# A change to a kernel

A Trainium2 kernel in raw Bass. Each change is traced through the code before it is run; then its result is given, and at the end why.

## The inputs

From the reference program:

~~~python
D_MODEL = 1024
BATCH = 1
SEQ = 256
DEPTH = 2
D_MLSTM = D_MODEL
N_MLSTM_HEADS = 4
MLSTM_HEAD_DIM = D_MLSTM // N_MLSTM_HEADS
D_CONV = D_MODEL
N_CONV_GROUPS = 8
D_MIX = D_MLSTM + D_CONV
D_IN_PROJ = 2 * D_MLSTM + 2 * D_CONV
MLSTM_CONV_K = 4
CONFORMER_CONV_K = 31
CHUNK = 128
D_FF = 4 * D_MODEL
N_ADA = 6
EPS = 1e-6
DEPTH_2 = 1
MEM_LEN = 256
RMS_EPS = 1e-6
NEG_INF = -1e30
FORCE = 1e6
POOL_WINDOWS = (2, 4, 8, 16)
POOL_GROUPS = len(POOL_WINDOWS)
POOL_GROUP_DIM = D_MODEL // 8
POOL_WIDTH = POOL_GROUPS * POOL_GROUP_DIM
NSA_HEADS = 16
NSA_KV_HEADS = 4
NSA_GROUP = NSA_HEADS // NSA_KV_HEADS
HEAD_DIM = 64
NSA_WIDTH = NSA_HEADS * HEAD_DIM
KV_WIDTH = NSA_KV_HEADS * HEAD_DIM
CMP_LEN = 32
CMP_STRIDE = 16
SEL_BLOCK = 64
N_SELECT = 16
WINDOW = 512
NSA_Q_BLOCK = 64
X_HEADS = 4
X_HEAD_DIM = 128
X_WIDTH = X_HEADS * X_HEAD_DIM
N_BUCKETS = 32
MAX_DISTANCE = 128
PEER_HEADS = 8
N_KEYS = 128
N_EXPERTS = N_KEYS * N_KEYS
PEER_QDIM = 256
PEER_HALF = PEER_QDIM // 2
def setup_inputs(seed=0):
    out = dict(first_inputs(seed))
    for name, value in second_inputs(seed + 1).items():
        if name != "x":
            out[name + "_2"] = value
    return out
def setup_inputs(seed=0):
    import zlib
    import numpy as np
    out = dict(_drawn_inputs(seed))
    spreads = {}
    factors = {'b_conv_m': 5.224,
     'g_mh': 3.716,
     'b_dw': 3.966,
     'g_cn': 2.967,
     'b_cn': 8.0,
     'pe_k_2': 64.0,
     'g_mem_2': 8.0,
     'g_ffn_2': 5.874,
     'rel_bias_2': 3.061,
     'pool_scale_2': 3.895}
    for name, (base, spread) in spreads.items():
        noise = np.random.default_rng([zlib.crc32(name.encode()), seed]).standard_normal(out[name].shape)
        drawn = base * np.exp(spread * noise) if base else spread * noise
        out[name] = __import__('jax').numpy.asarray(drawn.astype(out[name].dtype))
    for name, factor in factors.items():
        out[name] = (out[name] * factor).astype(out[name].dtype)
    return out
~~~

## The kernel

This version passes the check below. Parts that the changes do not touch are left out, as marked.

~~~python
from contextlib import ExitStack
import concourse.bass as bass
import numpy as np
from concourse import mybir
ALU = mybir.AluOpType
ACT = mybir.ActivationFunctionType
AX = mybir.AxisListType
F32 = mybir.dt.float32
U32 = mybir.dt.uint32
P = 128
T = 256
D = 1024
CT = D // P
DEPTH = 2
H = 4
DH = 256
# ... lines 17 to 20 left out
EPS = 1e-6
# ... lines 22 to 30 left out
B_CONV_M, G_MH, B_DW, G_CN, B_CN = 80, 88, 96, 104, 112
W_DW, W_CONV = 120, 368
NPC = 400
NH, G, R, HD = 16, 4, 4, 64
# ... lines 35 to 84 left out
def job_columns(a, name, l, j):
# ... lines 86 to 98 left out
    base = name.rstrip("0123456789")
    j = int(name[len(base):])
    if base in ("pool", "qx", "gm"):
        c = {"pool": 0, "qx": QX0, "gm": GM0}[base] + 256 * j
        return a["w_in_2"][0][:, c:c + 256]
    if base in ("memk", "memv"):
        c = 512 * (base == "memv") + 256 * j
        return a["w_mem_kv_2"][0][:, c:c + 256]
    if base in ("pool_out", "x_out"):
# ... lines 108 to 160 left out
def build_program(nc, a, out):
    ctx = ExitStack()
    with ctx:
        def sb(name, shape, dt=F32):
            return ctx.enter_context(nc.sbuf_tensor(name, shape, dt))
        ring = sb("ring", [P, RING, SLOT])
        xT = sb("xT", [P, CT, T])
        hT = sb("hT", [P, CT, T])
        tmp = sb("tmp", [P, CT, T])
# ... lines 170 to 175 left out
        U = cut(8192).rearrange("p (c t) -> p c t", t=T)
        xc = cut(2048).rearrange("p (c t) -> p c t", t=T)
        qT = cut(2048).rearrange("p (c t) -> p c t", t=T)
        kT = cut(2048).rearrange("p (c t) -> p c t", t=T)
        vtok = cut(2048).rearrange("p (s e) -> p s e", s=2)
# ... lines 181 to 207 left out
        bias = [piece(26624, 2048).rearrange("p (h t) -> p h t", h=NH), piece(28672, 4096).rearrange("p (h t) -> p h t", h=NH)]
# ... lines 209 to 229 left out
        small = sb("small", [P, 3584])
        def small_piece(lo, n, rows=P):
            return small[0:rows, lo:lo + n]
# ... lines 233 to 240 left out
        ident = sb("ident", [P, P])
        ones = sb("ones", [P, P])
        eps_col = sb("eps_col", [P, 1])
        causal = sb("causal", [P, 2, T])
        wpg = small_piece(1504, 512).rearrange("p (g d) -> p g d", g=4)
        pick = small_piece(2048, 512).rearrange("p (h q) -> p h q", h=H)
# ... lines 247 to 249 left out
        gates = small_piece(3328, 256)
        vwide = sb("vwide", [P, T])
        vrow = vwide[0:64, :]
        to_row = sb("to_row", [P, CT, CT])
        fold = to_row[:, CT - 1, :]
        grow = wqkv.rearrange("p m c e -> p (m c e)")[0:H, 0:7 * T].rearrange("p (n t) -> p n t", t=T)
        fgr = grow[:, 0:3, :]
        lrow = grow[:, 3:7, :]
# ... lines 258 to 269 stand in the diff
        bgate = small_piece(448, 96).rearrange("p (s n) -> p s n", s=2)
        has = sb("has", [P, 1])
        cmpv = small_piece(384, 2 * NCMP).rearrange("p (g c) -> p g c", g=2)
        cmpk = small_piece(2560, G * NCMP).rearrange("p (g c) -> p g c", g=G)
        cmp_rows = small_piece(3072, P, 64)
        vc = small_piece(544, 256, NCMP).rearrange("p (g e) -> p g e", g=2)
        pcmp = small_piece(800, 120).rearrange("p (b r c) -> p b r c", b=2, r=R)
        pcmpT = small_piece(920, 512, NCMP).rearrange("p (r t) -> p r t", r=R)
        stat = small_piece(1432, 72).rearrange("p (b n m r) -> p b n m r", b=2, n=3, m=3)
# ... lines 279 to 281 left out
        top_v = small_piece(0, 64).rearrange("p (c k) -> p c k", k=TOPK)
        top_i = small_piece(256, 64).bitcast(U32).rearrange("p (c k) -> p c k", k=TOPK)
        top_f = small_piece(512, 64).rearrange("p (c k) -> p c k", k=TOPK)
        best = small_piece(768, 32).rearrange("p (c k) -> p c k", k=TOPK)
        pos = small_piece(896, 32).bitcast(U32).rearrange("p (c k) -> p c k", k=TOPK)
        half = small_piece(1024, 64).bitcast(U32).rearrange("p (c k) -> p c k", c=2)
        half_f = small_piece(1280, 64).rearrange("p (c k) -> p c k", c=2)
        part = small_piece(1536, 64).rearrange("p (c k) -> p c k", c=2)
# ... lines 290 to 295 stand in the diff
        bias_dram = nc.dram_tensor("bias_dram", (P, NH, 512), F32, kind="Internal").ap()
        pj = [ctx.enter_context(nc.psum_tensor(f"pj{i}", [P, 2, T], F32)) for i in range(2)]
        st = ctx.enter_context(nc.psum_tensor("st", [P, CT, T], F32))
        ms = [ctx.enter_context(nc.psum_tensor(f"ms{i}", [P, 2, T], F32)) for i in range(2)]
        sems = {}
        def sem(name):
            if name not in sems:
                sems[name] = ctx.enter_context(nc.semaphore(name))
            return sems[name]
# ... lines 305 to 333 left out
        def _(sp):
# ... lines 335 to 349 left out
            def load_layer(l):
                if l:
                    sp.wait_ge(sem("head_done"), H * l)
# ... lines 353 to 358 left out
                sp.dma_start(wvT, a["wvT"][l].rearrange("p (c d) -> p c d", d=DH)).then_inc(sem("wg_in"), 16)
# ... lines 360 to 374 left out
        def _(pool):
            nc.gpsimd.memset(ident[:, :], 0.0).then_inc(sem("pool_c"), 1)
            nc.gpsimd.memset(causal[:, :, :], 0.0).then_inc(sem("pool_c"), 1)
            nc.gpsimd.memset(pick[:, :, :], 0.0).then_inc(sem("pool_c"), 1)
            nc.gpsimd.memset(to_row[:, :, :], 0.0)
            nc.gpsimd.memset(bg[:, :], 0.0)
# ... lines 381 to 386 stand in the diff
                                    pattern=[[-1, P]], channel_multiplier=1)
            nc.gpsimd.affine_select(out=causal[:, :, :], in_=causal[:, :, :], compare_op=ALU.is_ge, fill=NEG, base=0,
# ... lines 389 to 394 stand in the diff
                                        pattern=[[-1, 2 * H]], channel_multiplier=1).then_inc(sem("pool_c"), 1)
            for n in range(4):
                i = nc.gpsimd.affine_select(out=pick[:, :, :], in_=pick[:, :, :], compare_op=ALU.not_equal, fill=1.0, base=-32 * n,
                                            pattern=[[-1, H], [0, P]], channel_multiplier=1)
                if n < 3:
# ... lines 400 to 404 left out
            nc.gpsimd.affine_select(out=has[:, :], in_=has[:, :], compare_op=ALU.is_ge, fill=0.0, base=-(CMP_LEN - 1),
                                    pattern=[[0, 1]], channel_multiplier=1)
# ... lines 407 to 415 left out
            pool.wait_ge(sem("head_done"), H * DEPTH)
# ... lines 417 to 422 left out
            pool.dma_start(bias_dram.rearrange("p h u -> h p u"), bias_w[0:NH, :].unsqueeze(1).broadcast_to([NH, P, 512])).then_inc(sem("bias_out"), 16)
            pool.wait_ge(sem("bias_out"), 16)
            for s in range(2):
                n = P * (s + 1)
                src = bass.AP(tensor=bias_dram.tensor, offset=255 - P * s, ap=[[NH * 512 - 1, P], [512, NH], [1, n]])
                pool.dma_start(bias[s], src).then_inc(sem("toeplitz_in"), 16)
# ... lines 429 to 459 left out
        def _(pe):
            bank = 0
            emptied = {"proj_drained": 0, "merge_drained": 0}
            emptied_at = []
            def take_bank(by="proj_drained", other=False):
                nonlocal bank
                if bank >= 2 and not other:
                    pe.wait_ge(sem(emptied_at[bank - 2][0]), emptied_at[bank - 2][1])
# ... lines 468 to 475 left out
            def row_of(lo, r, k):
                return pick[lo:lo + k, r, :]
# ... lines 478 to 483 left out
            def spread_x():
# ... lines 485 to 487 left out
                nc.tensor.matmul(ms[1][:, 0, :], ones[:, :], x_diag, start=True, stop=True).then_inc(sem("x_spread"), 1)
            def keep_awake(b, n):
                for _ in range(n):
                    nc.tensor.matmul(b, ones[:, :], causal[:, 0, :], start=True, stop=True)
            def norm_pair(n, mem=None):
# ... lines 493 to 502 left out
                nc.tensor.matmul(ms[0][:, 0, :], ones[:, :], y_diag, start=True, stop=True).then_inc(sem("y_spread"), 1)
# ... lines 504 to 565 left out
            for l in range(DEPTH):
# ... lines 567 to 581 left out
                drained = bank
                pe.wait_ge(sem("wqkv_in"), 16 * (l + 1))
                def heads_of(m, src, ready=None):
                    for h in range(H):
# ... lines 586 to 592 left out
                        i.then_inc(sem("qkv_made"), 1)
                for hp in range(2):
                    for s in range(2):
                        if s == 0:
                            pe.wait_ge(sem("proj_drained"), drained - 2 * (1 - hp))
# ... lines 598 to 603 left out
                        i.then_inc(sem("qkv_made"), 1)
# ... lines 605 to 614 left out
                pe.wait_ge(sem("proj_drained"), bank)
# ... lines 616 to 627 left out
                if l:
                    take_bank(other=True)
                    wide_tile(("w_in", l, 4), 1, st[:, 0:2, :])
                    b = take_bank()
                    for n in range(2):
                        mem_half("memk1", n, b)
# ... lines 634 to 651 stand in the diff
                            i = nc.tensor.matmul(ms[1][:, s, t0:T], kT[:, 2 * h + d, P * s:P * s + P], qT[:, 2 * h + d, t0:T],
                                                 start=(d == 0), stop=(d == 1))
                    i.then_inc(sem("scores_made"), 1)
                    z = ("w_in", l, 5 + h)
                    if h < 3:
# ... lines 657 to 666 stand in the diff
                                                 start=(s == 0), stop=(s == 1))
# ... lines 668 to 696 stand in the diff
                pe.wait_ge(sem("var_inverse"), 2 * l + 1)
                for h in range(H):
                    q = 32 * (h % 2)
                    i = nc.tensor.matmul(st[:, 2 * (h % 2) + h // 2, :], row_of(q, h // 2, 32), vwide[q:q + 32, :], start=True, stop=True)
                i.then_inc(sem("hm_spread"), 1)
# ... lines 702 to 708 stand in the diff
                        if j == 0 and half:
                            pe.wait_ge(sem("mix_ready"), CT * l + k - 7)
                        elif j == 0 and k % 2 == 0:
                            pe.wait_ge(sem("mlstm_ready"), 4 * l + k // 2 + 1)
                        i = nc.tensor.matmul(b[:, 0, :], w[:, k, :], U[:, 8 + k, :], start=(k == 0), stop=(k == 15))
                    if half:
                        i.then_inc(sem("slot_used"), 1)
                begun = [take_bank(), take_bank()]
# ... lines 717 to 725 stand in the diff
                    q = c // 2
                    i = nc.tensor.matmul(ms[0][32 * q:32 * q + 32, 0, :], to_rows(c % 2), tmp[:, c, :], start=(c % 2 == 0), stop=(c % 2 == 1))
                i.then_inc(sem("var_made"), 1)
                take_bank(other=True)
                begun.append(ms[1])
                out_half(2, begun[2], 0)
                pe.wait_ge(sem("var_inverse"), 2 * l + 2)
                for c in range(CT):
                    at = 2 * (c % 4) + c // 4
                    q = 32 * (at // 2)
                    i = nc.tensor.matmul(st[:, at, :], row_of(q, at % 2, 32), vwide[q:q + 32, :], start=True, stop=True)
# ... lines 737 to 748 left out
                for j in range(16):
# ... lines 750 to 762 left out
                    if j == 1:
                        pe.wait_ge(sem("proj_drained"), hidden)
# ... lines 765 to 771 left out
            def columns(name, src, by="proj_drained", k_tiles=CT, tiles=(0, 1), last=True):
# ... lines 773 to 904 left out
            def fill(name):
# ... lines 906 to 1017 left out
        def _(act):
            steps = 0
            def link(i):
                nonlocal steps
                steps += 1
                i.then_inc(sem("act_step"), 1)
                act.wait_ge(sem("act_step"), steps)
            norms = 0
            bank = 0
            qkv = 0
            stds = 1
            def std_x():
# ... lines 1030 to 1032 left out
                nc.scalar.activation(x_inv, x_pos, ACT.Sqrt, bias=eps_col[:, 0:1], scale=1.0 / D).then_inc(sem("x_std"), 1)
            def norm_pair(n):
                act.wait_ge(sem("sums_kept"), n + 1)
                nc.scalar.activation(y_inv, y_sum, ACT.Sqrt, bias=eps_col[:, 0:1], scale=1.0 / D).then_inc(sem("y_std"), 1)
# ... lines 1037 to 1044 left out
            for c in range(CT):
                nc.scalar.activation(tmp[:, c, :], xT[:, c, :], ACT.Square).then_inc(sem("x_squared"), 1)
# ... lines 1047 to 1049 left out
            nc.scalar.activation(x_rstd, ms[1][:, 0, :], ACT.Sqrt, bias=eps_col[:, 0:1], scale=1.0 / D).then_inc(sem("x_std"), 1)
            act.wait_ge(sem("params_in"), 16)
            def drain(dst, func, n=2, job=None, other=None):
                nonlocal bank, qkv
                if job:
                    act.wait_ge(sem("slot_used"), job_at[job] + 1)
                else:
                    qkv += 1
                    act.wait_ge(sem("qkv_made"), qkv)
                i = nc.scalar.activation(dst, (other or pj[bank % 2])[:, 0:n, :], func)
                i.then_inc(sem("proj_drained"), 1)
                bank += 1
                return i
            h_tiles = 0
            def finish_h(l, shift):
                nonlocal h_tiles
                for c in range(CT):
                    h_tiles += 1
                    act.wait_ge(sem("h_scaled"), h_tiles)
                    nc.scalar.activation(hT[:, c, :], hT[:, c, :], ACT.Identity, bias=modc[:, l, shift + c:shift + c + 1]).then_inc(sem("h_ready"), 1)
            def drain_y(l, which, c, job, other=None):
# ... lines 1071 to 1074 left out
                nc.scalar.activation(y[:, c, :], src, ACT.Copy, scale=mod_scale[:, l, which, c:c + 1]).then_inc(sem("y_kept"), 1)
                if c > 1:
                    act.wait_ge(sem("y_summed"), CT * n + c)
                nc.scalar.activation(y_sq if c else y_acc, src, ACT.Square).then_inc(sem("proj_drained"), 1)
                bank += 1
                act.wait_ge(sem("y_kept"), CT * n + c + 1)
                nc.scalar.activation(yg_sq if c else yg_acc, y[:, c, :], ACT.Square).then_inc(sem("y_squared"), 1)
            def drain_u(l, js, other=None):
                for j in js:
                    drain(U[:, 2 * j:2 * j + 2, :], ACT.Sigmoid if j >= 12 or 4 <= j < 8 else ACT.Copy, job=("w_in", l, j), other=other)
            def keep_mem(dst, name):
                act.wait_ge(sem("slot_used"), job_at[(name, 2, 0)] + 1)
                return nc.scalar.copy(dst, st[:, 0:2, :])
            for l in range(DEPTH):
                finish_h(l, 0)
                if l == 0:
                    nc.scalar.activation(gsum[:, 0:1], eps_col[:, :], ACT.Sigmoid)
                if l:
                    keep_mem(kxT[:, 0:2, :], "memk0")
# ... lines 1094 to 1101 stand in the diff
                    if h == 1:
                        drain_u(l, W_IN_ORDER[11:12])
                        act.wait_ge(sem("wvg_made"), l + 1)
                        nc.scalar.copy(wvg, ms[0][:, 0, 0:64]).then_inc(sem("wvg_kept"), 1)
                    if h:
                        drain(qT[:, 2 * h - 2:2 * h, :], ACT.Copy)
                drain(qT[:, 6:8, :], ACT.Copy)
                for h in range(H):
                    drain(kT[:, 2 * h:2 * h + 2, :], ACT.Copy)
                act.wait_ge(sem("gates_made"), l + 1)
                nc.scalar.activation(gates[:, :], ms[0][:, 0, :], ACT.Identity, bias=bg[:, 0:1]).then_inc(sem("gates_kept"), 1)
                act.wait_ge(sem("qkv_made"), 12 * (l + 1))
                act.wait_ge(sem("fg_moved"), l + 1)
                link(nc.scalar.activation(fgr[:, 0, :], ms[0][0:H, 1, :], ACT.Copy))
                link(nc.scalar.activation(fgr[:, 1, :], fgr[:, 0, :], ACT.Abs))
# ... lines 1117 to 1145 stand in the diff
                    act.wait_ge(sem("gn_centred"), 4 * l + b + 1)
                    nc.scalar.activation(tmp[:, 2 * b:2 * b + 2, :], U[:, 16 + 2 * b:18 + 2 * b, :], ACT.Square).then_inc(sem("gn_squared"), 1)
                act.wait_ge(sem("var_made"), 2 * l + 2)
                nc.scalar.activation(vwide[:, :], ms[0][:, 0, :], ACT.Sqrt, bias=eps_col[:, 0:1], scale=1.0 / P).then_inc(sem("var_std"), 1)
                for c in range(CT):
                    if c % 2 == 0:
                        act.wait_ge(sem("gn_scaled"), 4 * l + c // 2 + 1)
                    nc.scalar.activation(U[:, 16 + c, :], U[:, 16 + c, :], ACT.Silu, bias=pc[:, l, B_CN + c:B_CN + c + 1],
                                         scale=pc[:, l, G_CN + c:G_CN + c + 1]).then_inc(sem("mix_ready"), 1)
# ... lines 1155 to 1162 left out
                for j in range(16):
# ... lines 1164 to 1166 left out
                    nc.scalar.activation(link_dst, link_dst, ACT.Square).then_inc(sem("proj_drained"), 1)
                    bank += 1
                act.wait_ge(sem("mod_kept"), 4 if l == 0 else 5)
                for c in range(CT):
                    drain_y(l, 3, c, ("w_ff2", l, 2 * c + 1))
                    if l == 0 and c == 3:
# ... lines 1173 to 1175 left out
                        nc.scalar.activation(mstat[:, 1, :], mstat[:, 0, :], ACT.Sqrt, bias=eps_col[:, 0:1], scale=1.0 / D).then_inc(sem("mem_std"), 1)
# ... lines 1177 to 1182 left out
                    if l == DEPTH - 1 and c == 1:
                        act.wait_ge(sem("mem_turned"), 2)
                        nc.scalar.copy(bias_w[0:NH, 0:T], ms[1][0:NH, 0, :]).then_inc(sem("bias_rows"), 1)
                norm_pair(2 * l + 1)
            def drain2(dst, name, func=ACT.Copy, shape=None):
# ... lines 1188 to 1193 left out
                return nc.scalar.activation(dst, src, func).then_inc(sem("proj_drained"), 1)
# ... lines 1195 to 1197 left out
            def keep_keys(m, name):
# ... lines 1199 to 1203 left out
                i.then_inc(sem("proj_drained"), 1)
# ... lines 1205 to 1208 left out
            act.wait_ge(sem("proj_drained"), bank)
# ... lines 1210 to 1226 left out
            nc.scalar.copy(cmpv[:, :, :].rearrange("p g c -> p (g c)"), ms[0][:, 0, 32:32 + 2 * NCMP]).then_inc(sem("cmp_kept"), 1)
            drain2(qxT[:, 0:2, :], "qx0")
            act.wait_ge(sem("bgate_made"), 1)
            nc.scalar.activation(bgate[:, :, :].rearrange("p s n -> p (s n)"), pj[bank_of()][:, 0, 0:96], ACT.Sigmoid).then_inc(sem("proj_drained"), 1)
# ... lines 1231 to 1233 left out
            nc.scalar.copy(vc[:, :, :].rearrange("p g e -> p (g e)"), ms[1][0:NCMP, 1, :]).then_inc(sem("cmp_kept"), 1)
            turned = 0
            def keep_fill(name):
# ... lines 1237 to 1240 left out
                elif name == "mix":
                    for m in range(2):
# ... lines 1243 to 1246 left out
                        i.then_inc(sem("proj_drained"), 1)
                        bank += 1
                    act.wait_ge(sem("proj_drained"), bank)
# ... lines 1250 to 1254 left out
                else:
                    j = int(name[4:])
                    drain2(poolT[:, 2 * j:2 * j + 2, :], name)
                    if j == 1:
                        act.wait_ge(sem("proj_drained"), bank)
# ... lines 1260 to 1276 left out
            for u, (g, s) in enumerate(UNITS):
# ... lines 1278 to 1280 left out
                if g != "x":
                    turned += 1
                    act.wait_ge(sem("turned"), turned)
                    nc.scalar.copy(pcmpT[0:nb, :, :].rearrange("p r t -> p (r t)"), spare[0:nb, :]).then_inc(sem("spare_kept"), 1)
                for m in range(1 if g == "x" else 2):
                    for j in range(2 if g == "x" else s + 1):
# ... lines 1287 to 1289 left out
                        if g == "x" and j == 0:
                            nc.scalar.copy(dst, spare).then_inc(sem("spare_kept"), 1)
                            continue
                        nc.scalar.copy(dst, pj[bank_of()][:, :, :].rearrange("p a t -> p (a t)")).then_inc(sem("proj_drained"), 1)
                        bank += 1
                act.wait_ge(sem("spare_kept"), u + 1)
                act.wait_ge(sem("proj_drained"), bank)
# ... lines 1297 to 1307 left out
                i.then_inc(sem("proj_drained"), 1)
                bank += 1
                act.wait_ge(sem("proj_drained"), bank)
# ... lines 1311 to 1314 left out
            def keep_query(j):
                nonlocal bank
                act.wait_ge(sem("slot_used"), job_at[(f"peer_q{j}", 2, 0)] + 1)
                nc.scalar.copy(qpT[:, 2 * j:2 * j + 2, :], pj[bank_of()][:, :, :]).then_inc(sem("qp_kept"), 1)
                act.wait_ge(sem("qp_kept"), j + 2)
                act.sem_inc(sem("proj_drained"), 1)
                bank += 1
            def keep_scores(j):
                act.wait_ge(sem("sub_scores"), j + 2)
                nc.scalar.copy(s_sb[:, j].rearrange("p c t -> p (c t)"), ms[j % 2][:, :, :].rearrange("p a t -> p (a t)")).then_inc(sem("sub_scores_kept"), 1)
# ... lines 1325 to 1332 left out
            def diagonals(g):
                first, size = GROUPS[g]
                act.wait_ge(sem("wgt_ready"), g + 1)
                for m in range(first, first + size):
# ... lines 1337 to 1339 left out
                    nc.scalar.activation(diag[:, m % NDIAG, :], ident[:, :], ACT.Copy, scale=wgt[:, u, k:k + 1]).then_inc(sem("diag_ready"), 1)
            for s in range(2):
                act.wait_ge(sem("acc_made"), s + 1)
                link(nc.scalar.activation(h_tok[:, s, :], acc[:, s, :], ACT.Square, accum_out=mstat[:, 0, s:s + 1]))
                nc.scalar.activation(mstat[:, 1, s:s + 1], mstat[:, 0, s:s + 1], ACT.Sqrt, bias=eps_col[:, 0:1], scale=1.0 / D).then_inc(sem("row_std"), 1)
                if s:
                    gate_exp(0)
                for hf in range(2):
                    act.wait_ge(sem("tok_turned"), 2 * s + hf + 1)
                    nc.scalar.copy(hT[:, 4 * hf:4 * hf + 4, P * s:P * s + P], pj[bank_of()][:, :, :].rearrange("p a t -> p (a t)").rearrange("p (c t) -> p c t", t=P)).then_inc(sem("hp_ready"), 1)
                    act.wait_ge(sem("hp_ready"), 2 * s + hf + 1)
                    act.sem_inc(sem("proj_drained"), 1)
# ... lines 1352 to 1359 left out
                act.sem_inc(sem("proj_drained"), 1)
                bank += 1
                act.wait_ge(sem("sub_scores"), s + 1)
                nc.scalar.copy(s_sb[:, 0, 2 * s:2 * s + 2, :], ms[0][:, s, :].rearrange("p (q t) -> p q t", q=2)).then_inc(sem("sub_scores_kept"), 1)
            def final_std(s):
                act.wait_ge(sem("v_used"), (2 * PH - 1 + s) * TOPK)
                link(nc.scalar.activation(h_tok[:, s, :], acc[:, s, :], ACT.Square, accum_out=mstat[:, 0, s:s + 1]))
                nc.scalar.activation(mstat[:, 1, s:s + 1], mstat[:, 0, s:s + 1], ACT.Sqrt, bias=eps_col[:, 0:1], scale=1.0 / D).then_inc(sem("row_std"), 1)
# ... lines 1368 to 1390 left out
            nc.scalar.activation(mstat[:, 1, 1:2], mstat[:, 0, 1:2], ACT.Sqrt, bias=mstat[:, 1, 0:1], scale=1.0 / D).then_inc(sem("row_std"), 1)
        @block.vector
        def _(dve):
# ... lines 1394 to 1400 left out
            def link(i):
                dve.wait_ge(sem("dve_step"), count(i))
# ... lines 1403 to 1445 left out
            def norm_pair(n, then):
# ... lines 1447 to 1461 left out
                for c in range(CT):
                    dve.wait_ge(sem("dve_step"), scaled[c])
                    nc.vector.tensor_tensor(xT[:, c, :], xT[:, c, :], y[:, c, :], ALU.add).then_inc(sem("x_ready"), 1)
# ... lines 1465 to 1481 left out
            def long_conv(l, pair, taps=range(KC)):
# ... lines 1483 to 1487 left out
                dve.wait_ge(sem("proj_drained"), 60 * l + (2 * pair + 2 if pair < 3 else 16))
# ... lines 1489 to 1491 left out
            def short_conv(l):
                dve.wait_ge(sem("proj_drained"), 60 * l + 10)
# ... lines 1494 to 1497 left out
            def ada_tile(w, at=None):
                nonlocal ada_at
                at = ada_at if at is None else at
                nc.vector.tensor_tensor_reduce(w, w, c_act, 1.0, 0.0, ALU.mult, ALU.add, mod_sum[:, at:at + 1]).then_inc(sem("ada_used"), 1)
# ... lines 1502 to 1506 left out
            def first_h(c):
# ... lines 1508 to 1510 left out
                nc.vector.scalar_tensor_tensor(hT[:, c, :], xT[:, c, :], mod_scale[:, 0, 0, c:c + 1], x_rstd, ALU.mult, ALU.mult).then_inc(sem("h_scaled"), 1)
            def ada_chunks(count_):
                first = (ada_at - ADA_FIRST) // 2
                for n in range(first, first + count_):
                    dve.wait_ge(sem(f"ada_full{n % ADA_BUFS}"), 16 * (n // ADA_BUFS + 1))
                    for m in range(2):
                        ada_tile(ada_in[:, n % ADA_BUFS, m, :])
# ... lines 1518 to 1549 left out
            for l in range(DEPTH):
# ... lines 1551 to 1556 left out
                link(nc.vector.scalar_tensor_tensor(lrow[:, 0, :], fgr[:, 0, :], 0.0, fgr[:, 2, :], ALU.min, ALU.subtract))
                link(nc.vector.tensor_tensor_scan(lrow[:, 3, :], lrow[:, 0, :], zrow[:, :], 0.0, ALU.add, ALU.add))
                link(nc.vector.tensor_tensor(lrow[:, 2, :], ms[0][0:H, 0, :], lrow[:, 3, :], ALU.subtract))
                link(nc.vector.tensor_tensor_scan(lrow[:, 0, :], lrow[:, 2, :], zrow[:, :], 0.0, ALU.max, ALU.add))
                nc.vector.tensor_scalar(m_rows, lrow[:, 0, :], -1.0, None, ALU.mult)
                nc.vector.tensor_tensor(lrow[:, 1, :], lrow[:, 3, :], lrow[:, 0, :], ALU.add).then_inc(sem("m_ready"), 1)
                if l == 0:
                    long_conv(l, 3, range(KC - 5, KC))
# ... lines 1565 to 1571 stand in the diff
                    dve.wait_ge(sem("w_ready"), hn + 1)
                    dve.wait_ge(sem("scores_made"), hn + 1)
                    for s in range(2):
# ... lines 1575 to 1593 stand in the diff
                def times_z(b):
                    dve.wait_ge(sem("dve_step"), scaled[b])
                    nc.vector.tensor_tensor(U[:, 8 + 2 * b:10 + 2 * b, :], tmp[:, 2 * b:2 * b + 2, :], U[:, 8 + 2 * b:10 + 2 * b, :],
                                            ALU.mult).then_inc(sem("mlstm_ready"), 1)
                scaled = []
                for b in range(4):
                    for c in (2 * b, 2 * b + 1):
                        i = nc.vector.scalar_tensor_tensor(tmp[:, c, :], tmp[:, c, :], col(l, G_MH, c), st[:, 2 * (b % 2) + b // 2, :], ALU.mult, ALU.mult)
# ... lines 1602 to 1605 left out
                for b in range(4):
                    dve.wait_ge(sem("gn_summed"), 4 * l + b + 1)
                    lo = (2 * b + 4) % CT
                    nc.vector.scalar_tensor_tensor(U[:, 16 + 2 * b:18 + 2 * b, :], st[:, lo:lo + 2, :], -1.0 / P, U[:, 16 + 2 * b:18 + 2 * b, :],
                                                   ALU.mult, ALU.add).then_inc(sem("gn_centred"), 1)
                dve.wait_ge(sem("var_std"), 2 * l + 2)
                nc.vector.reciprocal(vwide[:, :], vwide[:, :]).then_inc(sem("var_inverse"), 1)
                for b in range(4):
                    dve.wait_ge(sem("gn_spread"), 4 * l + b + 1)
                    nc.vector.tensor_tensor(U[:, 16 + 2 * b:18 + 2 * b, :], U[:, 16 + 2 * b:18 + 2 * b, :], st[:, 2 * b:2 * b + 2, :], ALU.mult).then_inc(sem("gn_scaled"), 1)
# ... lines 1616 to 1645 left out
            dve.wait_ge(sem("proj_drained"), GATE_BANK - 5)
            both_halves(k2T[0])
            dve.wait_ge(sem("proj_drained"), GATE_BANK - 3)
# ... lines 1649 to 1651 left out
            dve.wait_ge(sem("proj_drained"), GATE_BANK)
# ... lines 1653 to 1655 left out
            def merge(job, tiles, branch, how):
# ... lines 1657 to 1666 left out
                nc.vector.tensor_tensor(dst, dst, g, ALU.add).then_inc(sem("merge_drained"), 1)
# ... lines 1668 to 1693 left out
            def probabilities(u):
# ... lines 1695 to 1698 left out
                if g == "x":
                    link(nc.vector.reciprocal(sv[:, 2, 1, :], sv[:, 1, 1, :]))
                    nc.vector.tensor_tensor(pb[:, 0], pb[:, 0], sv[:, 2, 1, :].unsqueeze(2).broadcast_to([P, R, T]), ALU.mult).then_inc(sem("probs_ready"), 1)
# ... lines 1702 to 1744 left out
            for j in range(2):
                for k in range(2):
                    done = ("half_slot", 2 + j + 1, MERGE_BANKS[8 + 2 * j + k]) if k == 0 else ("slot_used", job_at[(f"x_out{j}", 2, 0)] + 1, MERGE_BANKS[8 + 2 * j + k])
# ... lines 1748 to 1766 left out
            def ids_of(u, at, n):
# ... lines 1768 to 1780 left out
                nc.vector.scalar_tensor_tensor(ids[:, TOPK * u + at:TOPK * u + at + n], part[:, 0, lo:hi], float(P), part[:, 1, lo:hi],
                                               ALU.mult, ALU.add).then_inc(sem("ids_ready"), 1)
# ... lines 1783 to 1861 left out
~~~

## The check

Each version is built for the chip and then run in the instruction-level simulator with its race detector on. The run must end, and the outputs must be finite and agree with the reference within bounds. A version can fail by a data race, a semaphore race, a deadlock, NaN or inf, wrong values, a read of memory that it has not written, or a refusal by the build. The simulator fills memory that was never written with NaN and refuses most reads of bytes that still belong to an earlier tile.

## Change 1, to the kernel above

~~~diff
--- before.py
+++ after.py
@@ -258,12 +258,14 @@
         ada_first = region[:, 0:16384].rearrange("p (j m d) -> p j m d", j=PAIRS, d=D)
         zrow = small_piece(3072, 256, H)
         m_rows = small_piece(1536, 256, H)
-        en_rows = small[32:32 + H, 1792:2048]
+        rows_at = small_piece(2560, 64, H)
+        en_rows = small_piece(1792, 256, 64)
+        den = small_piece(1280, 256, 64)
+        den_eps = small_piece(2624, 256, 64)
+        tiny_col = small_piece(2900, 1)
         rcol = sb("rcol", [P, 2, H])
         wlog = small_piece(0, 512).rearrange("p (s t) -> p s t", s=2)
         sT = small_piece(512, 512).rearrange("p (s t) -> p s t", s=2)
-        en_b = small_piece(1024, 256)
-        den = small_piece(1280, 256)
         pc2 = sb("pc2", [P, 20])
         pe_T = sb("pe_T", [P, 2, CMP_LEN])
         wgn = small_piece(0, 384).rearrange("p (k n) -> p k n", k=CT)
@@ -290,6 +292,7 @@
         ids = small_piece(1792, 256).bitcast(U32)
         gate = small_piece(2048, 256).rearrange("p (u k) -> p u k", k=TOPK)
         gsum = sb("gsum", [P, 2 * PH])
+        v_mean = gsum[:, 8:16]
         dots = small_piece(2304, 256).rearrange("p (u k) -> p u k", k=TOPK)
         wgt = small_piece(2560, 256).rearrange("p (u k) -> p u k", k=TOPK)
         iota16 = sb("iota16", [P, TOPK])
@@ -381,6 +384,8 @@
             nc.gpsimd.memset(ones[:, :], 1.0)
             nc.gpsimd.memset(vwide[:, :], 0.0)
             nc.gpsimd.memset(eps_col[:, :], EPS)
+            nc.gpsimd.memset(tiny_col[:, :], 1e-36)
+            nc.gpsimd.memset(rows_at[:, :], 0.0)
             nc.gpsimd.memset(zrow[:, :], 0.0).then_inc(sem("pool_c"), 1)
             pool.wait_ge(sem("pool_c"), 4)
             nc.gpsimd.affine_select(out=ident[:, :], in_=ident[:, :], compare_op=ALU.not_equal, fill=1.0, base=0,
@@ -389,6 +394,8 @@
                                     pattern=[[-P, 2], [1, T]], channel_multiplier=-1)
             nc.gpsimd.affine_select(out=to_row[:, 0:CT - 1, :], in_=to_row[:, 0:CT - 1, :], compare_op=ALU.not_equal, fill=1.0, base=0,
                                     pattern=[[1, CT - 1], [-1, CT]], channel_multiplier=0)
+            nc.gpsimd.affine_select(out=rows_at.rearrange("p (q c) -> p q c", q=2), in_=rows_at.rearrange("p (q c) -> p q c", q=2),
+                                    compare_op=ALU.not_equal, fill=1.0, base=0, pattern=[[-1, 2], [-2, 32]], channel_multiplier=1)
             for n, at in enumerate((0, 40, 80, 120)):
                 pool.wait_ge(sem("pool_c"), 4 + n)
                 nc.gpsimd.affine_select(out=fold[:, :], in_=fold[:, :], compare_op=ALU.not_equal, fill=1.0, base=-at,
@@ -634,18 +641,26 @@
                 else:
                     wide("w_in", l, [4])
                     keep_awake(st[:, 0, :], 6)
-                pe.wait_ge(sem("rows_ready"), l + 1)
+                pe.wait_ge(sem("m_ready"), l + 1)
                 for s in range(2):
                     i = nc.tensor.transpose(ms[0][:, 0, H * s:H * s + H], lrow[:, 2, P * s:P * s + P], ident[0:H, 0:H])
                 i.then_inc(sem("r_turned"), 1)
+                nc.tensor.matmul(st[0:64, 5, :], rows_at, lrow[:, 1, :], start=True, stop=True).then_inc(sem("r_turned"), 1)
+                def to_rows(r):
+                    return to_row[:, :, :].rearrange("p r c -> p (r c)")[:, CT * r:CT * r + 32]
+                def head_var(h):
+                    q, r = h % 2, h // 2
+                    pe.wait_ge(sem("hm_squared"), H * l + h + 1)
+                    for e in range(2):
+                        i = nc.tensor.matmul(st[32 * q:32 * q + 32, 2, :], to_rows(r), qT[:, 2 * h + e, :], start=(r == 0 and e == 0), stop=(h == 3 and e == 1))
+                    return i
                 for h in range(H):
                     hn = l * H + h
                     if h == 0:
                         pe.wait_ge(sem("rcol_kept"), l + 1)
                     else:
                         pe.wait_ge(sem("head_done"), hn)
-                    nc.tensor.matmul(ms[0][:, 0, :], row_of(0, h, H), m_rows, start=True, stop=True)
-                    nc.tensor.matmul(st[:, 2, :], row_of(32, h, H), en_rows, start=True, stop=True).then_inc(sem("rows_spread"), 1)
+                    nc.tensor.matmul(ms[0][:, 0, :], row_of(0, h, H), m_rows, start=True, stop=True).then_inc(sem("rows_spread"), 1)
                     for s in range(2):
                         t0 = P * s
                         for d in range(2):
@@ -657,10 +672,16 @@
                         b = take_bank()
                         wide_tile(z, 0, b)
                     else:
-                        keep_awake(st[:, 0, :], 3)
+                        for done in range(3):
+                            head_var(done)
                     pe.wait_ge(sem("s_ready"), hn + 1)
+                    q, r = h % 2, h // 2
                     for s in range(2):
-                        i = nc.tensor.matmul(st[:, 4, P * s:T], ones[:, :], sT[:, s, P * s:T], start=(s == 0), stop=(s == 1))
+                        i = nc.tensor.matmul(st[32 * q:32 * q + 32, 4, P * s:T], to_rows(r), sT[:, s, P * s:T], start=(r == 0 and s == 0), stop=(r == 1 and s == 1))
+                    if h == 3:
+                        i.then_inc(sem("den_made"), 1)
+                    if h:
+                        pe.wait_ge(sem("hm_squared"), hn)
                     for e in range(2):
                         for s in range(2):
                             i = nc.tensor.matmul(st[:, 6 + e, P * s:T], vtok[:, s, DH * h + P * e:DH * h + P * e + P], sT[:, s, P * s:T],
@@ -668,29 +689,20 @@
                     i.then_inc(sem("num_made"), 1)
                     if h < 3:
                         wide_tile(z, 1, b)
-                for h in range(H):
-                    if h == 3:
-                        keep_awake(ms[1][:, 0, :], 2)
-                    pe.wait_ge(sem("head_done"), l * H + h + 1)
-                    for e in range(2):
-                        i = nc.tensor.matmul(st[:, h, :], ones[:, :], tmp[:, 2 * h + e, :], start=(e == 0), stop=(e == 1))
-                    i.then_inc(sem("hm_summed"), 1)
-                def to_rows(r):
-                    return to_row[:, :, :].rearrange("p r c -> p (r c)")[:, CT * r:CT * r + 32]
-                for r in range(H // 2):
-                    for e in range(2):
-                        for q in range(2):
-                            h = 2 * r + q
-                            if e == 0:
-                                pe.wait_ge(sem("hm_squared"), H * l + h + 1)
-                            i = nc.tensor.matmul(ms[0][32 * q:32 * q + 32, 0, :], to_rows(r), hT[:, 2 * h + e, :],
-                                                 start=(r == 0 and e == 0), stop=(r == H // 2 - 1 and e == 1))
-                i.then_inc(sem("var_made"), 1)
-                pe.wait_ge(sem("conv_ready"), 4 * (l + 1))
-                for c in range(4):
-                    i = nc.tensor.matmul(st[:, 4 + c, :], ones[:, :], U[:, 16 + c, :], start=True, stop=True)
+                def group_sums(c):
+                    i = nc.tensor.matmul(st[:, (c + 4) % CT, :], ones[:, :], U[:, 16 + c, :], start=True, stop=True)
                     if c % 2:
                         i.then_inc(sem("gn_summed"), 1)
+                pe.wait_ge(sem("den_ready"), l + 1)
+                for q in (0, 32):
+                    nc.tensor.matmul(st[q:q + 32, 2, :], ident[0:64, q:q + 32], den_eps, start=False, stop=(q == 0))
+                pe.wait_ge(sem("conv_ready"), 4 * (l + 1))
+                group_sums(0)
+                group_sums(1)
+                head_var(3).then_inc(sem("var_made"), 1)
+                pe.wait_ge(sem("head_done"), H * (l + 1))
+                group_sums(2)
+                group_sums(3)
                 if l:
                     b = take_bank()
                     mem_half("memv0", 0, b)
@@ -702,7 +714,7 @@
                 if l:
                     mem_half("memv0", 1, b)
                 else:
-                    keep_awake(ms[1][:, 0, :], 4)
+                    keep_awake(ms[1][:, 0, :], 2)
                 def out_half(j, b, half):
                     w = ring_slot(("w_out", l, j)).rearrange("p (k n) -> p k n", n=P)
                     for k in range(8 * half, 8 * half + 8):
@@ -717,9 +729,7 @@
                 for j in range(2):
                     out_half(j, begun[j], 0)
                 for c in range(4, CT):
-                    i = nc.tensor.matmul(st[:, c - 4, :], ones[:, :], U[:, 16 + c, :], start=True, stop=True)
-                    if c % 2:
-                        i.then_inc(sem("gn_summed"), 1)
+                    group_sums(c)
                 for c in range(CT):
                     if c % 2 == 0:
                         pe.wait_ge(sem("gn_squared"), 4 * l + c // 2 + 1)
@@ -1094,8 +1104,18 @@
                 drain_u(l, W_IN_ORDER[:10])
                 for hp in range(2):
                     for s in range(2):
-                        drain(vtok[:, s, 512 * hp:512 * hp + 512].rearrange("p (a t) -> p a t", a=2), ACT.Copy)
+                        qkv += 1
+                        act.wait_ge(sem("qkv_made"), qkv)
+                        for h in (2 * hp, 2 * hp + 1):
+                            i = nc.scalar.activation(vtok[:, s, DH * h:DH * h + DH], pj[bank % 2][:, h % 2, :], ACT.Identity, accum_out=v_mean[:, H * s + h:H * s + h + 1])
+                        i.then_inc(sem("proj_drained"), 1)
+                        bank += 1
                 drain_u(l, W_IN_ORDER[10:11])
+                act.wait_ge(sem("proj_drained"), bank)
+                link(nc.scalar.activation(v_mean, v_mean, ACT.Copy, scale=-1.0 / DH))
+                for s in range(2):
+                    for h in range(H):
+                        nc.scalar.activation(vtok[:, s, DH * h:DH * h + DH], vtok[:, s, DH * h:DH * h + DH], ACT.Identity, bias=v_mean[:, H * s + h:H * s + h + 1])
                 for h in range(H):
                     act.wait_ge(sem("conv_m_ready"), H * l + h + 1)
                     nc.scalar.activation(xc[:, 2 * h:2 * h + 2, :], xc[:, 2 * h:2 * h + 2, :], ACT.Silu).then_inc(sem("xc_ready"), 1)
@@ -1117,29 +1137,24 @@
                 link(nc.scalar.activation(fgr[:, 1, :], fgr[:, 1, :], ACT.Exp, scale=-1.0))
                 nc.scalar.activation(fgr[:, 2, :], fgr[:, 1, :], ACT.Ln, bias=ones[0:H, 0:1]).then_inc(sem("softplus"), 1)
                 drain_u(l, [4], st[:, 0:2, :] if l else None)
-                act.wait_ge(sem("m_ready"), l + 1)
-                nc.scalar.activation(en_rows, lrow[:, 1, :], ACT.Exp, scale=-1.0).then_inc(sem("rows_ready"), 1)
                 if l:
                     drain(kxT[:, 2:4, :], ACT.Copy, job=("memk1", 2, 0))
-                act.wait_ge(sem("r_turned"), l + 1)
+                act.wait_ge(sem("r_turned"), 2 * l + 1)
                 nc.scalar.copy(rcol[:, :, :].rearrange("p s h -> p (s h)"), ms[0][:, 0, 0:2 * H]).then_inc(sem("rcol_kept"), 1)
+                act.wait_ge(sem("r_turned"), 2 * l + 2)
+                nc.scalar.activation(en_rows, st[0:64, 5, :], ACT.Exp, scale=-1.0)
                 for h in range(H):
                     hn = l * H + h
-                    act.wait_ge(sem("rows_spread"), hn + 1)
-                    if hn:
-                        act.wait_ge(sem("head_done"), hn)
-                    nc.scalar.copy(en_b[:, :], st[:, 2, :]).then_inc(sem("en_kept"), 1)
                     act.wait_ge(sem("wlog_ready"), hn + 1)
                     nc.scalar.activation(wlog[:, 0, :], wlog[:, 0, :], ACT.Exp)
                     nc.scalar.activation(wlog[:, 1, P:T], wlog[:, 1, P:T], ACT.Exp).then_inc(sem("w_ready"), 1)
+                    act.wait_ge(sem("num_made"), hn + 1)
+                    nc.scalar.activation(qT[:, 2 * h:2 * h + 2, :], st[:, 6:8, :], ACT.Square).then_inc(sem("hm_squared"), 1)
                     if h < 3:
                         drain_u(l, [5 + h])
                         nc.scalar.activation(gsum[:, 0:1], eps_col[:, :], ACT.Exp)
-                for h in range(H):
-                    act.wait_ge(sem("hm_centred"), H * l + h + 1)
-                    nc.scalar.activation(hT[:, 2 * h:2 * h + 2, :], tmp[:, 2 * h:2 * h + 2, :], ACT.Square).then_inc(sem("hm_squared"), 1)
                 act.wait_ge(sem("var_made"), 2 * l + 1)
-                nc.scalar.activation(vrow, ms[0][0:64, 0, :], ACT.Sqrt, bias=eps_col[0:64, 0:1], scale=1.0 / DH).then_inc(sem("var_std"), 1)
+                nc.scalar.activation(vrow, st[0:64, 2, :], ACT.Sqrt, bias=tiny_col[0:64, 0:1], scale=1.0 / DH).then_inc(sem("var_std"), 1)
                 if l:
                     drain(vx[:, :, 0:256], ACT.Copy, job=("memv0", 2, 0))
                 for b in range(4):
@@ -1565,7 +1580,7 @@
                 dve.wait_ge(sem("rcol_kept"), l + 1)
                 for h in range(H):
                     hn = l * H + h
-                    dve.wait_ge(sem("en_kept"), hn + 1)
+                    dve.wait_ge(sem("rows_spread"), hn + 1)
                     for s in range(2):
                         i = nc.vector.scalar_tensor_tensor(wlog[:, s, P * s:T], ms[0][:, 0, P * s:T], rcol[:, s, h:h + 1], causal[:, s, P * s:T], ALU.add, ALU.add)
                     i.then_inc(sem("wlog_ready"), 1)
@@ -1575,19 +1590,16 @@
                         i = nc.vector.scalar_tensor_tensor(sT[:, s, P * s:T], ms[1][:, s, P * s:T], DH ** -0.5, wlog[:, s, P * s:T], ALU.mult, ALU.mult)
                     i.then_inc(sem("s_ready"), 1)
                     if l == 0:
-                        ada_chunks(1)
-                    dve.wait_ge(sem("num_made"), hn + 1)
-                    link(nc.vector.scalar_tensor_tensor(den[:, :], st[:, 4, :], -1.0, en_b[:, :], ALU.mult, ALU.max))
-                    link(nc.vector.tensor_tensor(den[:, :], den[:, :], st[:, 4, :], ALU.max))
-                    link(nc.vector.reciprocal(den[:, :], den[:, :]))
-                    nc.vector.tensor_tensor(tmp[:, 2 * h:2 * h + 2, :], st[:, 6:8, :], den[:, :].unsqueeze(1).broadcast_to([P, 2, T]), ALU.mult).then_inc(sem("head_done"), 1)
+                        ada_chunks((2, 1, 1, 0)[h])
+                    if h == 3:
+                        dve.wait_ge(sem("den_made"), l + 1)
+                        link(nc.vector.scalar_tensor_tensor(den, st[0:64, 4, :], -1.0, en_rows, ALU.mult, ALU.max))
+                        link(nc.vector.tensor_tensor(den, den, st[0:64, 4, :], ALU.max))
+                        nc.vector.scalar_tensor_tensor(den_eps, den, DH * EPS, den, ALU.mult, ALU.mult).then_inc(sem("den_ready"), 1)
+                    dve.wait_ge(sem("hm_squared"), hn + 1)
+                    nc.vector.tensor_copy(tmp[:, 2 * h:2 * h + 2, :], st[:, 6:8, :]).then_inc(sem("head_done"), 1)
                 if l == 0:
                     modulation(0, 16, 24, (2,))
-                for h in range(H):
-                    dve.wait_ge(sem("hm_summed"), H * l + (2 if h < 2 else 4))
-                    for e in range(2):
-                        i = nc.vector.scalar_tensor_tensor(tmp[:, 2 * h + e, :], st[:, h, :], -1.0 / DH, tmp[:, 2 * h + e, :], ALU.mult, ALU.add)
-                    i.then_inc(sem("hm_centred"), 1)
                 dve.wait_ge(sem("var_std"), 2 * l + 1)
                 nc.vector.reciprocal(vrow, vrow).then_inc(sem("var_inverse"), 1)
                 dve.wait_ge(sem("hm_spread"), l + 1)
~~~

### Trace

1. Hunks in order.
 - Buffers: `rows_at` (2560..2624, 4 rows), `en_rows` (1792..2048, 64 rows), `den` (1280..1536, now 64 rows), `den_eps` (2624..2880, 64 rows), `tiny_col` (2900); `en_b` is gone. `v_mean` is `gsum[:, 8:16]`.
 - Pool: two memsets, one `affine_select`.
 - PE: `m_ready` replaces `rows_ready`; a matmul into `st[0:64, 5]`; the row-32 spread is gone; denominators gather in `st[.., 4]`, variances in `st[.., 2]`; group sums are reordered; a `keep_awake` shrinks.
 - ACT: v is centred in `vtok`; `en_rows` comes from PSUM; squares go to `qT`; Sqrt reads `st[0:64, 2]`.
 - DVE: ada counts `(2, 1, 1, 0)`; den for all heads at h=3; a plain copy to `tmp`; the mean subtraction is gone.

2. Does the algebra hold? The output was (n - mean n)/den, normalised with EPS. Since n is linear in v, centring v over 256 columns centres n. Then (n/den)/sqrt(var n/den² + EPS) = n/sqrt(var n + EPS·den²). `den_eps` holds `DH * EPS`·den², and Sqrt scales by `1.0 / DH`, giving exactly that. The sums of `sT` do not use v, so the denominator is unaffected.

3. Row placement. `to_row` flattened has ones at 9k, so `to_rows(0)` has column 0 and `to_rows(1)` column 1, with spare columns 9, 10, 18 and so on. Head h=2r+q lands on row 32q+r. `rows_at` is one where p = q+2c: head 3 is q=1, c=1, row 33. `row_of(q, h // 2, 32)` picks 32q+r. All three agree. Rows without a head have log 0 and exp 1, so den is at least 1 there and the reciprocal stays finite. All 64 rows are written before they are read.

4. Pool setup. The `rows_at` memset precedes the `zrow` memset, whose increment gives the `pool.wait_ge(sem("pool_c"), 4)` before the new select. The select touches partitions 0..3, one Q7 core. The increments counted by `pool_c` are unchanged, and later ones on that queue follow the select. The consumers' initial waits are in left-out lines.

5. v centring. The two Identity reads use `pj[bank % 2][:, h % 2, :]`, the halves that the single drain wrote, and there is one `proj_drained` increment per pass, four as before. Column `H * s + h` runs 0..7, inside the eight columns of `v_mean`; the dummy writes use only `gsum[:, 0:1]`. The mean reads the accumulators after `act.wait_ge(sem("proj_drained"), bank)`, and `link` holds the bias readers until the scale by -1/256 completes. PE reads `vtok` after `s_ready`, which follows `w_ready` from a later ACT instruction; the Trainium skill's PSUM page calls that engine's queue strict FIFO.

6. PSUM banks: `st` has 1 KiB per index, so 2,3 are bank 1, 4,5 bank 2, 6,7 bank 3.
 - Bank 2: the rows matmul is read by ACT for `en_rows`; the first write to `st[.., 4]` waits `s_ready`, behind `w_ready`, behind that read. No collision.
 - h=0 starts quadrant 0, h=1 starts quadrant 1, and h=2 and h=3 accumulate without start. Between them PE writes `ms`, pj banks, bank 1 and bank 3, so no start clears the bits that the Trainium skill's PSUM page ties to bank × quadrant.
 - Bank 1: heads 0 and 1 start, head 2 adds, `den_eps` adds to both quadrants, then head 3 adds. `group_sums(0)` and `(1)` intervene with start, but on indices 4 and 5, bank 2. Quadrant 0 stops at `stop=(q == 0)` and quadrant 1 at head 3.
 - Is `st[.., 4]` still being read then? `den_ready` comes from the third DVE op, behind two links, and PE waits for it.

7. Semaphores, l=0. `r_turned` reaches 1 with the transposes and 2 with the rows matmul; ACT waits 1 then 2. l=1: 3 and 4, matching `2 * l + 1` and `2 * l + 2`. Head 0: PE `rows_spread` 1, DVE `wlog_ready` 1, ACT `w_ready` 1, DVE `s_ready` 1, PE den and num, `num_made` 1, ACT `hm_squared` 1, DVE copy, `head_done` 1. Head 2 repeats with 3. Head 3: `head_var` wants `hm_squared` 1..3, all present; `den_made` 1 comes before num, then `den_ready` 1, with no dependence on `hm_squared` 4. PE next takes `head_var(3)` at 4, then `head_done` 4. At l=1 the same line waits 8. No cycle appears.

8. Reads of bank 3: ACT squares, then DVE copies after `hm_squared`, so two readers never meet. PE overwrites 6,7 only after `head_done` of the previous head. `sT` of the next head is written after `hm_squared`, hence after num. `qT[:, 2h:2h+2]` is overwritten after `num_made`, which PE raises after the scores that read those tiles; MATMULs complete in program order.

9. Group sums. `(c + 4) % CT` sends 0..3 to 4..7 and 4..7 to 0..3; DVE reads `lo = (2 * b + 4) % CT`. `group_sums(2)`, index 6, waits `head_done` 4, so the h=3 copy is finished. `hm_spread` rewrites index 2 only after `var_inverse`, behind the ACT read. The second variance uses `ms[0]`, last read for head 3 before `head_done`.

10. Ada counts: 2+1+1+0 = 4, as before; `ada_chunks(0)` loops over nothing. The second chunk is now needed before `head_done` 1. Could its DMA sit behind a ring load that needs head 1? The loader lines are left out, so this is not settled.

11. New names and lifetimes. `den`, `en_rows` and `m_rows` are finished before the last `head_done`. But `den_eps`, `tiny_col` and `qT[:, 6:8]` are read by PE or ACT possibly after it, while `pool.wait_ge(sem("head_done"), H * DEPTH)` and `load_layer` gate loads on that semaphore. Printed loads name `wvT` and the later `bias`; where `wvT` and the pieces of lines 247-249 lie is left out. No printed write at that point hits 2624..2901 or `qT`. The printed aliases in 2560..2901 are `cmpk` (to 2620 if NCMP is 15) and `wgt`, both later in the program.

12. Operands and ranges. The DVE den ops have at most one PSUM input; `den` and `en_rows` both start at partition 0. GpSimd touches only SBUF. `ident[0:64, 32:64]` with 64-row `den_eps` gives 32 output rows at partition 32. 1e-36 is a normal fp32 value. Since m is at least the input gate's value at that step, exp(-m) squared overflows only for gates near -44, which nothing printed suggests.

13. Weighing. No certain fault is found. The open risks are an unseen load gated on `head_done` over `qT` or the 2560..2901 space, and the moved ada chunk. The riskiest printed access is the start-less `den_eps` add in bank 1, closed by the group sums falling on `(c + 4) % CT`, bank 2. The forecast is a pass, with a race as the main alternative.

Verdict before the run: it passes the check (chance of passing: 72 in 100).

### Result

The version passed the check. It also gave the right result on a Trainium2 chip.

## Why change 1 passed

A near version failed with a data race:

~~~text
RaceCondition: Single-core race (core 0)
READ(gsum) without proper synchronization with prior op WRITE(gsum) which is Activation instruction #37, but this READ is only synchronized with Activation instructions through #36.
Prior Instruction I-6727 : ACT Activation wait:S[qkv_made]>=4 out=[dt.float32@region_set+15872:[[32768, 128], [1, 256]], dt.float32@gsum_set+14:[[16, 128], [1, 1]]] in=[dt.float32@pj1_set:[[512, 128], [1, 256]], 0, 1, 0] func=ActivationFunctionType.Identity 
Current Instruction I-6731 : ACT Activation out=[dt.float32@gsum_set+8:[[16, 128], [1, 8]]] in=[dt.float32@gsum_set+8:[[16, 128], [1, 8]], 0, -0.00390625, 0] func=ActivationFunctionType.Copy  update:S[act_step]++1
~~~

From that version to this one:

~~~diff
--- before.py
+++ after.py
@@ -653,5 +653,5 @@
                     pe.wait_ge(sem("hm_squared"), H * l + h + 1)
                     for e in range(2):
-                        i = nc.tensor.matmul(st[32 * q:32 * q + 32, 2, :], to_rows(r), qT[:, 2 * h + e, :], start=(r == 0 and e == 0), stop=False)
+                        i = nc.tensor.matmul(st[32 * q:32 * q + 32, 2, :], to_rows(r), qT[:, 2 * h + e, :], start=(r == 0 and e == 0), stop=(h == 3 and e == 1))
                     return i
                 for h in range(H):
@@ -1112,4 +1112,5 @@
                         bank += 1
                 drain_u(l, W_IN_ORDER[10:11])
+                act.wait_ge(sem("proj_drained"), bank)
                 link(nc.scalar.activation(v_mean, v_mean, ACT.Copy, scale=-1.0 / DH))
                 for s in range(2):
@@ -1596,5 +1597,5 @@
                         link(nc.vector.tensor_tensor(den, den, st[0:64, 4, :], ALU.max))
                         nc.vector.scalar_tensor_tensor(den_eps, den, DH * EPS, den, ALU.mult, ALU.mult).then_inc(sem("den_ready"), 1)
-                    dve.wait_ge(sem("num_made"), hn + 1)
+                    dve.wait_ge(sem("hm_squared"), hn + 1)
                     nc.vector.tensor_copy(tmp[:, 2 * h:2 * h + 2, :], st[:, 6:8, :]).then_inc(sem("head_done"), 1)
                 if l == 0:
~~~

The easiest place to break is the mean of v. Each Identity activation in the `vtok` passes leaves a row sum through `accum_out=v_mean[:, H * s + h:H * s + h + 1]`, and a later step on the same engine reads all eight columns in place with `scale=-1.0 / DH`.

The near version had no wait there. Its message names I-6727, which waits `qkv_made` 4, reads `pj1_set` and writes `gsum_set+14`: 14 - 8 = 6 = `H * s + h` with s=1, h=2, in the last pass. I-6731 reads `gsum_set+8`, eight columns, with scale -0.00390625 = -1/256, ordered only through Activation #36 while the write is #37.

The added `act.wait_ge(sem("proj_drained"), bank)` closes it. The second activation of every pass (h=1 or h=3) increments `proj_drained`, and `bank` counts that pass and the drain after it. `link` then holds the bias readers until the scaling is done.

The rule is in the message: an earlier ACT instruction on the same queue does not by itself order a read of its result. The Trainium skill's Vector engine page reports a ScalarE accumulator output read stale when the next op uses it as `scale`. Here a drain lies between; whether the chip would read stale is not run.

The trace in hindsight. The forecast was right. Step 5 decided it: it names the `proj_drained` wait before the accumulators are read, the line whose absence fails the near version.

Step 12 is false in "overflows only for gates near -44". The instruction multiplies `den` by `DH * EPS` = 2.56e-4 before the second `den`, so fp32 overflows for m near -(88.7 + 8.3) / 2, about -48.5. Step 5 also misnames the `pj` halves as ones "that the single drain wrote": the drain read them and wrote `vtok`.

Step 10 (the moved ada chunk) and step 11 (loads gated on `head_done` over `qT` and 2560..2901) rested on left-out lines. The pass shows no deadlock and no race there in the simulator, and the chip run gave the right result. Step 4 also left the consumers' initial waits to unseen lines; the pass shows no race on them.

To carry over. When a change adds `accum_out` sums that a later instruction on the same engine reads, look for a semaphore wait that counts the producing instructions, or a later compute instruction on that queue, or for an explicit drain. Queue position alone was a race here.
